# A change to a kernel

A Trainium2 kernel in raw Bass. Each change is traced through the code before it is run; then its result is given, and at the end why.

## The inputs

From the reference program:

~~~python
D_MODEL = 1024
BATCH = 1
SEQ = 256
DEPTH = 2
HEAD_DIM = 64
A_HEADS = 8
A_KV = 2
B_HEADS = 8
B_KV = 2
C_HEADS = 16
D_FF = 2816
GRID_W = 64
Q_BLOCK = 128
WINDOW = 128
NA_KH = 8
NA_KW = 16
ROPE_THETA = 10000.0
EPS = 1e-6
EVEN_IN = (A_HEADS + 2 * A_KV + B_HEADS + 2 * B_KV) * HEAD_DIM
EVEN_OUT = (A_HEADS + B_HEADS) * HEAD_DIM
ODD_IN = 3 * C_HEADS * HEAD_DIM
ODD_OUT = C_HEADS * HEAD_DIM
NEG_INF = -1e30
DEPTH_2 = 1
N_META = 16
BLK = 128
META_BLK = BLK
MLA_HEADS = 6
MLA_Q_RANK = 256
MLA_KV_RANK = 128
MLA_NOPE = 64
MLA_ROPE = 32
MLA_V = 64
DIFF_HEADS = 4
DIFF_QK = 32
DIFF_V = 2 * DIFF_QK
SWA_HEADS = 6
SWA_KV_HEADS = 2
SWA_HD = 64
REL_BUCKETS = 32
REL_MAX_DIST = 128
N_BIAS_HEADS = DIFF_HEADS + SWA_HEADS
D_FF_2 = -(-(8 * D_MODEL) // (3 * 256)) * 256
NEG_INF_2 = -1e30
D_IN = sum(IN_WIDTHS)
IN_OFFSETS = tuple(sum(IN_WIDTHS[:i + 1]) for i in range(len(IN_WIDTHS) - 1))
D_MIX = MLA_HEADS * MLA_V + DIFF_HEADS * DIFF_V + SWA_HEADS * SWA_HD
def setup_inputs(seed=0):
    out = dict(first_inputs(seed))
    for name, value in second_inputs(seed + 1).items():
        if name != "x":
            out[name + "_2"] = value
    return out
def setup_inputs(seed=0):
    import zlib
    import numpy as np
    out = dict(_drawn_inputs(seed))
    spreads = {}
    factors = {'a_q_norm': 5.744,
     'a_k_norm': 6.304,
     'b_sink': 8.0,
     'c_rel_bias': 2.761,
     'attn_norm_2': 3.943,
     'mla_q_norm_2': 8.0,
     'mla_kv_norm_2': 8.0,
     'diff_lambda_2': 64.0,
     'diff_subln_2': 39.177,
     'swa_sinks_2': 43.236,
     'ffn_norm_2': 4.041,
     'final_norm_2': 8.119}
    for name, (base, spread) in spreads.items():
        noise = np.random.default_rng([zlib.crc32(name.encode()), seed]).standard_normal(out[name].shape)
        drawn = base * np.exp(spread * noise) if base else spread * noise
        out[name] = __import__('jax').numpy.asarray(drawn.astype(out[name].dtype))
    for name, factor in factors.items():
        out[name] = (out[name] * factor).astype(out[name].dtype)
    return out
~~~

## The kernel

This version passes the check below. Parts that the changes do not touch are left out, as marked.

~~~python
import math
from contextlib import ExitStack
import numpy as np
import concourse.bass as bass
from concourse import mybir
F32 = mybir.dt.float32
F32R = mybir.dt.float32r
ACT = mybir.ActivationFunctionType
ALU = mybir.AluOpType
AX = mybir.AxisListType
P = 128
D = 1024
SEQ = 256
TT = SEQ // P
KT = D // P
# ... lines 16 to 42 left out
PAIRS = 8
# ... lines 44 to 149 left out
        at = [h in z for z in SWA_PAIRS].index(True)
# ... lines 151 to 181 left out
    return un.u <= ODD_U[-1].u
def is_odd(un):
    return ODD_U[0].u <= un.u <= ODD_U[-1].u
def turn_bank(un):
    return un.t % 2
def diff_bank(pair):
    return 2 + BANK_NO["turned", pair] % 2
def width_of(un, t):
    return SEQ if un.u < len(EVEN_U) + len(ODD_U) else SEEN[t]
IN_HALVES = [FIRST[8] + CHUNK_BLOCK[c] for c in (2, 3)]
def loads_of(n):
    return n // RING + 1 + sum(z <= n and z % RING == n % RING for z in IN_HALVES)
def widths():
    out = []
    for kind, n in STEPS:
        out += [2 * 416 if kind == "second" and 6 <= i < 10 else BLK for i in range(n)]
    return out
def build(nc, a, out):
    ctx = ExitStack()
    with ctx:
        def sb(name, shape, dt=F32):
            return ctx.enter_context(nc.sbuf_tensor("sb_" + name, shape, dt))
        def sem(name):
            return ctx.enter_context(nc.semaphore(name))
# ... lines 206 to 213 stand in the diff
        work = sb("work", [P, TT, WORK])
        mwork = sb("mwork", [P, MWORK])
        qt = sb("qt", [P, 11, SEQ])
        kt = sb("kt", [P, 10, KEYS2])
        prob = sb("prob", [P, N_PB, TT, KEYS2])
        prob_t = sb("prob_t", [P, 2, 3 * SEQ])
        bias_t = sb("bias_t", [P, N_BT, TT, KEYS2])
        const = sb("const", [P, N_CONST])
        small = sb("small", [P, 640])
        ones = sb("ones", [P, P])[:, :]
        gain_rows = sb("gain_rows", [9 * KT, P])[:, :]
        gain_t = sb("gain_t", [P, 10 * KT])[:, :]
        row6 = sb("row6", [P, SEQ])[:, :]
        q_turned = bias_t[:, :, :, :].rearrange("p b t c -> p (b t c)")[:, 0:N_TURNED]
        q_tables = q_turned[:, 0:4 * SEQ].rearrange("p (m s c) -> p m s c", m=2, s=2)
        q_swaps = q_turned[:, 4 * SEQ:4 * SEQ + 2 * P].rearrange("p (m c) -> p m c", m=2)
        of_head = q_turned[:, 4 * SEQ + 2 * P:N_TURNED]
        axial = sb("axial", [P, 2, TT, HD])
        head_gain = sb("head_gain", [P, 2 * HD])
        gain_last = qt[:, 0:4, :].rearrange("p a c -> p (a c)")
        w_kvb = kt[:, 7:10, :].rearrange("p a c -> p (a c)")[:, 0:2 * MLA_H * NOPE]
        onehot = qt[0:32, 0:3, :].rearrange("p a c -> p (a c)")[:, 0:NB_DIST + N_BIAS]
        far_mask = qt[0:N_BIAS, 3:6, :].rearrange("p a c -> p (a c)")[:, 0:NB_DIST]
        dist_bias = kt[0:N_BIAS, 0:4, :].rearrange("p (s a) c -> p s (a c)", s=2)[:, :, 0:NB_DIST]
# ... lines 238 to 240 left out
        gu = ctx.enter_context(nc.psum_tensor("gu", [P, 2, 2, 512], F32))
# ... lines 242 to 249 left out
        halves = flat[:, 0:1024].rearrange("p (b w c) -> p b w c", b=2, w=2)
        sums = flat[:, 1024:2048].rearrange("p (b w c) -> p b w c", b=2, w=2)
        tanhs = flat[:, 2048:2560].rearrange("p (b c) -> p b c", b=2)
        gated = flat[:, 2560:3072].rearrange("p (b c) -> p b c", b=2)
        hidden = flat[:, 3072:3584].rearrange("p (b c) -> p b c", b=2)
        xn = flat[:, 3584:3584 + TT * D].rearrange("p (t c) -> p t c", t=TT)
        x_sq = flat[:, 3584:5632].rearrange("p (b c) -> p b c", b=4)
        rstd_row = flat[:, 6016:6272]
        sq_acc = flat[:, 6272:7296].rearrange("p (b c) -> p b c", b=2)
        row7 = rstd_row
        w_qb = [work[:, 1, 2400:3168], work[:, 0, 2144:2912]]
        rot_table = work[:, 0, 2912:3424]
        kv_latent = work[:, 0, 3424:3424 + KEYS2]
        q_latent = work[:, 1, 3168:3680]
        near_rows = bias_t[:, :, :, :].rearrange("p b t c -> p (b t c)")[:, 0:4 * (2 * ROWS - 1) * GRID_W].rearrange(
            "p (h r c) -> p h r c", h=4, r=2 * ROWS - 1)
        x_rows = bias_t[:, :, :, :].rearrange("p b t c -> p (b t c)")[:, 0:TT * D].rearrange("p (t c) -> p t c", t=TT)
        inner_sq = flat[:, 0:2048].rearrange("p (b c) -> p b c", b=4)
        gain_meta = kt[0:META, 6:10, :].rearrange("p a c -> p (a c)")[:, 0:D]
        def out_pair(kind, pair):
            at = OUT_ORDER[kind].index(pair)
            if at < 3:
                return hid_t[:, at, :, :].rearrange("p s c -> p (s c)")
            if at < 5:
                return out_t[:, at - 3, :]
# ... lines 275 to 280 stand in the diff
            c = 4 * un.out[0] + un.out[1]
            return hrstd[:, c:c + 4:2] if un.out[1] == 0 else hrstd[:, c:c + 3:2]
        def mixed(kind, b):
            if kind == "ffn":
                return y[:, b, :]
            return gu[:, b, 1, :] if b < 2 else y[:, b - 2, :]
        def x_bank(b):
            return x[:, 2 * b:2 * b + 2, :].rearrange("p k c -> p (k c)")
        meta_x, meta_xn = mwork[:, 0:D], mwork[:, D:2 * D]
        sq_sum, mean_sq, rstd = small[:, 0:24], small[:, 24:48], small[:, 48:72]
        hsum, hmean, hrstd = small[:, 72:104], small[:, 104:136], small[:, 136:168]
        neg_max, p_sum, e_sink, p_rcp = (
            small[:, c:c + TT * N_PB].rearrange("p (b t) -> p b t", b=N_PB) for c in range(460, 460 + 4 * TT * N_PB, TT * N_PB))
        sinks, neg_sinks = small[:, 184:198], small[:, 200:214]
        lam_e, lam = small[:, 216:218], small[:, 218:219]
        lam_s = small[:, 220:222]
        minus_half = small[:, 222:223]
        last_means = small[:, 214:216]
        meta_prob = small[:, 512:640].rearrange("p (b h t c) -> p b h t c", b=2, h=2, t=TT)
        lam_in = small[:, 224:352]
        lam_prod = small[:, 352:416]
        q_gain_col, q_gain_swap = small[:, 448:449], small[:, 449:450]
        cq_gain_col, ckv_gain_col = small[:, 456:458], small[:, 458:459]
        r_square, r_scale = small[:, 452:454], small[:, 454:456]
        k_gain, sub_gain = head_gain[:, 0:HD], head_gain[:, HD:2 * HD]
# ... lines 306 to 323 left out
        meta_hi, meta_split, out_squares, out_rstd = sem("meta_hi"), sem("meta_split"), sem("out_squares"), sem("out_rstd")
# ... lines 325 to 328 left out
        meta_ready, job_done, job_copied = sem("meta_ready"), sem("job_done"), sem("job_copied")
# ... lines 330 to 332 left out
        pv_done, out_hi, out_split = sem("pv_done"), sem("out_hi"), sem("out_split")
        last_gain_loaded = sem("last_gain_loaded")
        q_table_loaded, even_row_made, even_row_copied = sem("q_table_loaded"), sem("even_row_made"), sem("even_row_copied")
        raw_copied, swapped, q_half, q_ready = sem("raw_copied"), sem("swapped"), sem("q_half"), sem("q_ready")
# ... lines 337 to 384 left out
        def _(sp):
# ... lines 386 to 423 left out
            for step in PLAN:
                if step[0] == "ffn":
                    ffn_loads(FIRST[step[1]], *FFN_W[step[2]])
                if step[0] == "mix":
# ... lines 428 to 465 left out
                    if step[2] == "odd":
                        for pair in range(PAIRS):
# ... lines 468 to 725 left out
        def _(act):
            def split_hi(n, slot, loads, w=BLK, first=False):
# ... lines 728 to 730 left out
                nc.scalar.activation(w_hi[:, slot, 0:w], w_raw[:, slot, 0:w], ACT.Copy).then_inc(hi_done, 1)
# ... lines 732 to 734 left out
            def norm(j):
# ... lines 736 to 744 left out
                for b in range(4):
                    act.wait_ge(x_updated, 4 * i + b + 1)
                    for k in (2 * b, 2 * b + 1):
                        nc.scalar.activation(act_t[:, k, 0:SEQ], x[:, k, :], ACT.Copy, scale=gain_t[:, g + k:g + k + 1]).then_inc(h_hi, 1)
# ... lines 749 to 762 left out
            def meta_to_hi():
                act.wait_ge(meta_turned, 1)
                src = y[:, 2, 0:KT * META].rearrange("p (k c) -> p k c", k=KT)
                for d in range(2):
                    ins = nc.scalar.activation(meta_v[:, :, d, d, :], src, ACT.Copy)
                ins.then_inc(meta_hi, 1)
            def final_norm():
# ... lines 770 to 779 left out
                nc.scalar.activation(xn[:, 1, 0:512], xn[:, 1, 0:512], ACT.Copy, scale=rstd[:, c + 1:c + 2]).then_inc(low_ready, 1)
                act.wait_ge(low_ready, 1)
                act.dma_start(out[0, P:2 * P, 0:512], xn[:, 1, 0:512]).then_inc(low_stored, 16)
            def copy_half(n, b, w):
                act.wait_ge(block_used, n + 1)
                nc.scalar.activation(halves[:, b, w, :], gu[:, b, w, SEQ:2 * SEQ], ACT.Copy).then_inc(half_copied, 1)
# ... lines 786 to 788 left out
            def hidden_to_hi(tile, n_free, b, h=None):
# ... lines 790 to 792 left out
                nc.scalar.activation(hid_t[:, b if h is None else h, 0, :], hidden[:, b, :], ACT.Copy).then_inc(hidden_hi, 1)
            def ffn(n0, tile0):
# ... lines 795 to 799 left out
                nc.scalar.activation(rstd_row, y[:, 0, 0:SEQ], ACT.Copy).then_inc(row_copied, 1)
# ... lines 801 to 861 left out
            def copy_probs(un):
# ... lines 863 to 866 left out
                elif un.t >= 2:
                    act.wait_ge(pv_done, un.t - 1)
                w = SEQ + P if un.diff else 2 * SEQ
                ins = nc.scalar.activation(prob_t[:, un.t % 2, 0:w], y[:, turn_bank(un), 0:w], ACT.Copy)
                if un.diff:
                    ins = nc.scalar.activation(prob_t[0:META, un.t % 2, 2 * SEQ:], y[0:META, 1 - turn_bank(un), 0:SEQ], ACT.Copy)
                ins.then_inc(probs_t_ready, 1)
            def finish_unit(un):
                if un.diff:
# ... lines 876 to 878 left out
                    nc.scalar.activation(dst, y[:, 2 + out_bank(un), 0:P].rearrange("p (t c) -> p t c", t=TT), ACT.Copy).then_inc(diff_copied, 1)
                elif un.u in PAIR_NO:
                    act.wait_ge(pv_done, un.t + 1)
                    nc.scalar.activation(out_of(un)[:, 0:SEQ], y[:, 2 + out_bank(un), 0:SEQ], ACT.Copy).then_inc(out_hi, 1)
            def odd_attention(n):
                for j in range(-2, PAIRS):
                    if j >= 1:
                        finish_unit(ODD_U[2 * j - 1])
                    if j < PAIRS - 2:
                        split_any(n)
                    if j == PAIRS - 1:
# ... lines 890 to 894 left out
                    if -1 <= j < PAIRS - 1:
                        exp(ODD_U[2 * j + 2])
                        exp(ODD_U[2 * j + 3])
                    if j < PAIRS - 2:
# ... lines 899 to 902 left out
            def latent_copy(step):
                act.wait_ge(latent_made, step + 1)
                bank = gu[:, latent_bank(step), 1, :]
                if step == 0:
                    for k in range(2):
                        ins = nc.scalar.activation(q_latent[:, k * SEQ:(k + 1) * SEQ], bank[:, k * SEQ:(k + 1) * SEQ], ACT.Copy,
                                                   scale=cq_gain_col[:, k:k + 1])
                elif step == 1:
                    ins = nc.scalar.activation(kv_latent, bank[:, 0:KEYS2], ACT.Copy, scale=ckv_gain_col)
                elif step == 2:
                    ins = nc.scalar.activation(kt[:, 6, :], bank[:, 0:KEYS2], ACT.Copy)
                elif step == 3:
                    ins = nc.scalar.activation(qt[:, 5:7, :], bank.rearrange("p (a c) -> p a c", a=2), ACT.Copy, scale=QK ** -0.5)
                elif step == 5:
                    ins = nc.scalar.activation(qt[:, 7, :], bank[:, 0:SEQ], ACT.Copy, scale=QK ** -0.5)
                elif step in (7, 8, 9):
                    ins = nc.scalar.activation(kt[:, step - 4, :], bank[:, 0:KEYS2], ACT.Copy)
                elif step in (10, 11):
                    ins = nc.scalar.activation(wcol(step - 10, S_V, MLA_H * HD), bank[:, 0:MLA_H * HD], ACT.Copy)
                else:
                    ins = nc.scalar.activation(mwork[0:MROWS, M_V:M_V + MLA_H * HD], bank[0:MROWS, 0:MLA_H * HD], ACT.Copy)
                ins.then_inc(latent_copied, 1)
            def exchange(c0, w, src):
                nc.scalar.activation(mwork[32:MROWS, c0:c0 + w], src[0:32, :], ACT.Copy)
                return nc.scalar.activation(mwork[0:32, c0:c0 + w], src[32:MROWS, :], ACT.Copy)
            def second_mix(n0):
# ... lines 929 to 938 left out
                for t in range(TT):
                    ins = nc.scalar.activation(wcol(t, S_DK, 512), gu[:, 0, t, :], ACT.Copy, scale=over_rms[t])
# ... lines 941 to 943 left out
                nc.scalar.activation(row7, y[:, 0, 0:SEQ], ACT.Copy)
                nc.scalar.activation(row6, y[:, 0, SEQ:2 * SEQ], ACT.Copy).then_inc(rows_copied, 1)
                split(5)
                for c in range(2):
                    act.wait_ge(k_turned, c + 1)
                    nc.scalar.activation(kt[:, c, :], y[:, 2 + c, 0:KEYS2], ACT.Copy).then_inc(k_copied, 1)
# ... lines 950 to 953 left out
                for j, pair in enumerate(SECOND_PAIRS):
# ... lines 955 to 958 left out
                    if j == 1:
# ... lines 960 to 963 left out
                        for t in range(TT):
                            ins = nc.scalar.activation(wcol(t, S_CQ, 416), gu[:, t, 1, 0:416], ACT.Copy, scale=over_rms[t])
                        ins.then_inc(proj_ready, 1)
                    if j == 2:
                        act.wait_ge(block_used, n0 + 12)
                        exchange(M_SK, 256, gu[:, 0, 1, 0:256]).then_inc(meta_exchanged, 1)
                        for t in range(TT):
                            ins = nc.scalar.activation(wcol(t, S_SK, 256), gu[:, 1, 1, t * SEQ:(t + 1) * SEQ], ACT.Copy, scale=over_rms[t])
                        ins.then_inc(proj_ready, 1)
                    if j == 3:
                        act.wait_ge(k_turned, 3)
                        nc.scalar.activation(kt[:, 2, :], gu[:, 1, 1, 0:KEYS2], ACT.Copy).then_inc(k_copied, 1)
# ... lines 976 to 985 left out
                    if j == 6:
                        for i in range(2):
                            act.wait_ge(diff_turned, i + 1)
                            nc.scalar.activation(out_pair("second", 3 + i)[:, 0:SEQ], y[:, diff_bank(i), 0:SEQ], ACT.Copy).then_inc(diff_hi, 1)
# ... lines 990 to 1006 left out
                    finish_unit(un)
                for k in range(1, KT - 2):
                    split(IN2_BLOCKS + k)
            def even_mix(n0):
                t0 = RSTD_COL[1]
                over_rms = [rstd[:, t0 + t:t0 + t + 1] for t in range(TT)]
                split_any(n0 + AHEAD)
                meta_to_hi()
                split_any(n0 + AHEAD + 1)
                act.wait_ge(rstd_ready, INDEX[1] + 1)
                act.wait_ge(block_used, n0 + 2)
                for t in range(TT):
                    ins = nc.scalar.activation(wcol(t, 2 * P, 2 * P), gu[:, 1, 0, t * SEQ:(t + 1) * SEQ], ACT.Copy, scale=over_rms[t])
                ins.then_inc(proj_ready, 1)
                act.wait_ge(even_row_made, 1)
                nc.scalar.activation(row6, y[:, 0, 0:SEQ], ACT.Copy).then_inc(even_row_copied, 1)
                split_any(n0 + AHEAD + 2)
                act.wait_ge(lam_sums, 1)
                nc.scalar.activation(lam_e, lam_s, ACT.Exp).then_inc(lam_exp, 1)
                split_any(n0 + AHEAD + 3)
                act.wait_ge(block_used, n0 + 4)
                for t in range(TT):
                    ins = nc.scalar.activation(wcol(t, 0, 2 * P), gu[:, 0, 0, t * SEQ:(t + 1) * SEQ], ACT.Copy, scale=over_rms[t])
                ins.then_inc(proj_ready, 1)
                def raw(c):
# ... lines 1032 to 1038 stand in the diff
                def split(c):
                    split_any(n0 + AHEAD + 4 + c)
                def keys(i):
# ... lines 1042 to 1048 stand in the diff
                for t in range(TT):
                    ins = nc.scalar.activation(wcol(t, E_SQ), wcol(t, 0), ACT.Square)
                ins.then_inc(keys_squared, 1)
                split(0)
                raw(1)
                split(1)
                exp(EVEN_U[0])
                exp(EVEN_U[1])
                raw(2)
                split(2)
                for j in range(PAIRS):
                    copy_probs(EVEN_U[2 * j])
                    copy_probs(EVEN_U[2 * j + 1])
                    if j + 1 < PAIRS:
                        exp(EVEN_U[2 * j + 2])
                        exp(EVEN_U[2 * j + 3])
                    if j + 3 < PAIRS:
                        raw(j + 3)
                    if j == 2:
                        keys(1)
                    finish_unit(EVEN_U[2 * j + 1])
                    if j + 3 <= PAIRS:
                        split(j + 3)
                for k in range(1, KT - 2):
                    split_any(n0 + AHEAD + 12 + k)
            def mix(kind, n0):
                if kind == "even":
                    even_mix(n0)
                    return
                if kind == "second":
                    second_mix(n0)
                    return
                _, groups, _, units, g0 = MIX[kind]
                n = n0 + AHEAD
                t0 = RSTD_COL[NORM_OF[kind]]
                over_rms = [rstd[:, t0 + t:t0 + t + 1] for t in range(TT)]
                for j, (c0, w) in enumerate(groups):
                    for c in range(4):
                        split_any(n)
                        n += 1
                    if j == 0:
                        act.wait_ge(rstd_ready, INDEX[NORM_OF[kind]] + 1)
                    act.wait_ge(block_used, n0 + 4 * j + 4)
                    to = c0 if kind != "odd" else c0 - 2 * D
                    for t in range(TT):
                        ins = nc.scalar.activation(wcol(t, to, w), gu[:, j % 2, t, 0:w], ACT.Copy, scale=over_rms[t])
                    ins.then_inc(proj_ready, 1)
                    if kind == "odd" and j == 0:
                        act.wait_ge(odd_row_made, 1)
                        nc.scalar.activation(row6, y[:, 0, 0:SEQ], ACT.Copy).then_inc(odd_row_copied, 1)
# ... lines 1099 to 1111 left out
            nc.scalar.activation(small[:, 223:224], ones[:, 0:1], ACT.Copy)
# ... lines 1113 to 1127 left out
        def _(dve):
# ... lines 1129 to 1163 left out
            def to_lo(j, b):
                i, g = INDEX[j], GAIN_COL[j]
                for k in (2 * b, 2 * b + 1):
                    dve.wait_ge(h_hi, 8 * i + k + 1)
                    nc.vector.scalar_tensor_tensor(out=act_t[:, k, SEQ:], in0=x[:, k, :], scalar=gain_t[:, g + k:g + k + 1],
                                                   in1=act_t[:, k, 0:SEQ].bitcast(F32), op0=ALU.mult, op1=ALU.subtract).then_inc(h_split, 1)
# ... lines 1170 to 1221 left out
            def meta_to_lo():
# ... lines 1223 to 1226 left out
                ins.then_inc(meta_split, 1)
            def final_norm():
# ... lines 1229 to 1233 left out
                for h in range(2):
                    cols = slice(h * 512, (h + 1) * 512)
                    dve.wait_ge(last_squares, h + 1)
                    nc.vector.tensor_tensor(xn[:, 1, cols], y[:, 2 + h, :], gain_last[:, cols], ALU.mult).then_inc(last_gained, 1)
# ... lines 1238 to 1327 left out
            def even_groups(n0):
                def split(i):
                    split_any(n0 + AHEAD + i)
                def query(c):
                    m = c // 4
                    dve.wait_ge(raw_copied, c + 1)
                    if c >= 1:
                        dve.wait_ge(q_ready, c)
                    nc.vector.scalar_tensor_tensor(out=work[:, 0, E_Q1:E_Q1 + SEQ], in0=raw_q(c),
                                                   scalar=q_gain_col if m else HD ** -0.5, in1=q_tables[:, m, 0, :],
                                                   op0=ALU.mult, op1=ALU.mult).then_inc(q_half, 1)
                def turn_query(c):
                    m = c // 4
                    dve.wait_ge(swapped, c + 1)
                    if m:
                        at = 4 * (c - 4)
                        nc.vector.tensor_copy(hsum[:, at:at + 4], gu[:, 1, 1, SEQ:SEQ + 4]).then_inc(head_sums, 1)
                    chain(nc.vector.scalar_tensor_tensor(out=work[:, 0, E_Q2:E_Q2 + SEQ], in0=gu[:, 1, 1, 0:SEQ],
                                                         scalar=q_gain_swap if m else HD ** -0.5, in1=q_tables[:, m, 1, :],
                                                         op0=ALU.mult, op1=ALU.mult))
                    dve.wait_ge(q_half, c + 1)
                    nc.vector.tensor_tensor(qt[:, (c + 4) % 8, :], work[:, 0, E_Q1:E_Q1 + SEQ], work[:, 0, E_Q2:E_Q2 + SEQ],
                                            ALU.add).then_inc(q_ready, 1)
                split(0)
                meta_to_lo()
                sinks_lambda_distances()
                dve.wait_ge(proj_ready, 1)
                rope_b(2 * P, 2, key_copies(E_KDUP + 256)).then_inc(prep_done, 1)
                dve.wait_ge(even_row_copied, 1)
                dve.wait_ge(q_table_loaded, 16)
                for s in range(2):
                    ins = nc.vector.tensor_tensor(q_tables[:, 0, s, :], q_tables[:, 0, s, :], row6, ALU.mult)
                chain(ins)
                split(1)
                split(2)
                query(0)
                split(3)
                turn_query(0)
                query(1)
                dve.wait_ge(keys_squared, 1)
                head_sums_of(E_SQ, 2, 16)
                scores(EVEN_U[0])
                scores(EVEN_U[1])
                turn_query(1)
                normalise(EVEN_U[0])
                normalise(EVEN_U[1])
                query(2)
                for j in range(PAIRS):
                    if j + 1 < PAIRS:
                        scores(EVEN_U[2 * j + 2])
                        scores(EVEN_U[2 * j + 3])
                    if j + 2 < PAIRS:
                        turn_query(j + 2)
                    if j + 3 <= PAIRS:
                        split(j + 4 + min(j, 2))
                    if j + 1 < PAIRS:
                        normalise(EVEN_U[2 * j + 2])
                        normalise(EVEN_U[2 * j + 3])
                    if j + 3 < PAIRS:
                        query(j + 3)
                    pair_lo(EVEN_U[2 * j + 1])
                    if j < 2:
                        split(2 * j + 5)
                    if j + 3 == PAIRS:
                        split(j + 7)
            def chunk_out(c, n0):
                dve.wait_ge(block_used, n0 + CHUNK_BLOCK[c] + 1)
                nc.vector.scalar_tensor_tensor(out=qt[:, c, :], in0=gu[:, CHUNK_BANK[c], 1, 0:SEQ], scalar=(DQK if c < 2 else HD) ** -0.5,
                                               in1=row7, op0=ALU.mult, op1=ALU.mult).then_inc(chunk_ready, 1)
            def turn_rot(i):
                step, rows = LATENT_ROTS[i], (P, 64)[i]
                dve.wait_ge(latent_made, step + 1)
                dve.wait_ge(w_qb_loaded, 16 * 9)
                tmp = mwork[0:rows, M_ROT:M_ROT + 2 * SEQ]
                chain(nc.vector.scalar_tensor_tensor(out=tmp, in0=gu[0:rows, latent_bank(step), 1, :], scalar=QK ** -0.5,
                                                     in1=rot_table[0:rows, :], op0=ALU.mult, op1=ALU.mult))
                nc.vector.tensor_tensor(qt[0:rows, 8 + i, :], tmp[:, 0:SEQ], tmp[:, SEQ:], ALU.add).then_inc(rot_copied, 1)
            def copy_second_probs(j):
                first, un = SECOND_PAIRS[j]
                if un.diff:
                    return
                dve.wait_ge(probs_turned, un.t + 1)
                dve.wait_ge(pv_done, first.t)
                nc.vector.tensor_copy(prob_t[:, un.t % 2, 0:2 * SEQ], y[:, turn_bank(un), :]).then_inc(probs_t_ready, 1)
            def second_mix(n0):
# ... lines 1413 to 1540 left out
            def to_heads(c, n0):
                dve.wait_ge(block_used, n0 + 9 + c)
                dst = (qt if c % 2 == 0 else kt)[:, c // 2, 0:SEQ]
                nc.vector.scalar_tensor_tensor(out=dst, in0=gu[:, c % 2, 1, 0:SEQ], scalar=HD ** -0.5 if c % 2 == 0 else 1.0,
                                               in1=row6, op0=ALU.mult, op1=ALU.mult).then_inc(qk_ready, 1)
            def odd_attention(n0, n):
                dve.wait_ge(odd_row_copied, 1)
                for j in range(-2, PAIRS):
                    if j >= 1:
                        pair_lo(ODD_U[2 * j - 1])
                    if j < PAIRS - 2:
                        to_heads(2 * j + 4, n0)
                        split_any(n)
                    if -1 <= j < PAIRS - 1:
# ... lines 1555 to 1558 left out
                    if j == PAIRS - 2:
                        split_any(n)
                        n += 1
                    if j < PAIRS - 2:
# ... lines 1563 to 1655 left out
        def _(pe):
# ... lines 1657 to 1680 left out
            def first_tile(n, j):
                i = INDEX[j]
                for k in range(KT):
                    pe.wait_ge(h_split, 8 * i + k + 1)
                    for w in range(2):
# ... lines 1686 to 1688 left out
                        cols = slice(k * P, (k + 1) * P)
# ... lines 1690 to 1692 left out
                        for q, (part, width) in enumerate(parts):
                            ins = nc.tensor.matmul(gu[:, 0, w, 0:width], part[:, s, cols], act_t[:, k, 0:width],
# ... lines 1695 to 1697 left out
            def opening_tile():
                for k, w in [(0, 0), (1, 0), (0, 1), (1, 1)] + [(k, w) for k in range(2, KT) for w in range(2)]:
                    pe.wait_ge(h_split, k + 1)
                    pe.wait_ge(hi_done, w + 1)
                    nc.tensor.matmul(gu[:, 0, w, :], w_hi[:, w, k * P:(k + 1) * P], act_t[:, k, :], start=(k == 0), stop=False)
                for w in range(2):
                    pe.wait_ge(lo_done, w + 1)
                    for k in range(KT):
                        ins = nc.tensor.matmul(gu[:, 0, w, 0:SEQ], w_lo[:, w, k * P:(k + 1) * P], act_t[:, k, 0:SEQ], start=False, stop=(k == KT - 1))
                    ins.then_inc(block_used, 1)
            def gate_up(n, slot, tile, b, between=None):
                for w in range(2):
# ... lines 1710 to 1713 left out
                    for k in range(KT):
                        if between and (w, k) == (0, KT - 2):
                            between()
                        cols = slice(k * P, (k + 1) * P)
# ... lines 1718 to 1720 left out
                        for i, (part, width) in enumerate(parts):
                            ins = nc.tensor.matmul(gu[:, b, w, 0:width], part[:, s, cols], act_t[:, k, 0:width],
                                                   start=(k == 0 and i == 0), stop=(k == KT - 1 and i == 1))
                    ins.then_inc(block_used, 1)
            def cols_block(n, slot, rhs_hi, rhs_lo, first):
                s = slot % RING
                pe.wait_ge(lo_done, n + 1)
                for b in range(4):
                    for c in range(2):
                        cols = slice((2 * b + c) * P, (2 * b + c + 1) * P)
                        for i, (part, rhs) in enumerate(((w_hi, rhs_hi), (w_hi, rhs_lo), (w_lo, rhs_hi))):
                            ins = nc.tensor.matmul(y[:, b, c * SEQ:(c + 1) * SEQ], part[:, s, cols], rhs,
                                                   start=(first and c == 0 and i == 0), stop=False, skip_group_check=True)
                ins.then_inc(block_used, 1)
            def out_ready(kind, at):
                if kind == "second" and OUT_ORDER[kind][at] in (3, 4):
                    pe.wait_ge(diff_split, OUT_ORDER[kind][at] - 2)
                elif kind == "second":
# ... lines 1739 to 1741 left out
            def half_block(n, kind, at, banks):
# ... lines 1743 to 1746 left out
                for b in banks:
                    for c in range(2):
                        cols = slice((2 * b + c) * P, (2 * b + c + 1) * P)
                        for i, (part, rhs) in enumerate(((w_hi, z[:, 0:SEQ]), (w_hi, z[:, SEQ:]), (w_lo, z[:, 0:SEQ]))):
                            ins = nc.tensor.matmul(mixed(kind, b)[:, c * SEQ:(c + 1) * SEQ], part[:, s, cols], rhs,
# ... lines 1752 to 1754 left out
            def last_cols(n, parts, order, done, kind="ffn"):
                waited = []
                for f, b in order:
# ... lines 1758 to 1764 left out
                    for c in range(2):
                        cols = slice((2 * b + c) * P, (2 * b + c + 1) * P)
                        for i, (part, rhs) in enumerate(((w_hi, rhs_hi), (w_hi, rhs_lo), (w_lo, rhs_hi))):
                            ins = nc.tensor.matmul(mixed(kind, b)[:, c * SEQ:(c + 1) * SEQ], part[:, s, cols], rhs,
# ... lines 1769 to 1773 left out
            def last_rows(n, parts, done):
                for t in range(TT):
                    tok = slice(t * P, (t + 1) * P)
                    for f, (lhs_hi, lhs_lo) in enumerate(parts):
# ... lines 1778 to 1782 left out
                        for i, (lhs, part) in enumerate(((lhs_hi, w_hi), (lhs_hi, w_lo), (lhs_lo, w_hi))):
                            for h in range(2 if t == 0 else 1):
                                ins = nc.tensor.matmul(y[:, 2 * t + h, :], lhs[:, tok], part[:, s, h * 512:(h + 1) * 512],
# ... lines 1786 to 1788 left out
                for f, (lhs_hi, lhs_lo) in enumerate(parts):
                    s = (n + f) % RING
                    for i, (lhs, part) in enumerate(((lhs_hi, w_hi), (lhs_hi, w_lo), (lhs_lo, w_hi))):
                        ins = nc.tensor.matmul(y[:, 3, :], lhs[:, P:2 * P], part[:, s, 512:1024],
                                               start=False, stop=(f == len(parts) - 1 and i == 2), skip_group_check=True)
                    ins.then_inc(block_used, 1)
            def rows_block(n, slot, lhs_hi, lhs_lo):
                s = slot % RING
                pe.wait_ge(lo_done, n + 1)
                for t in range(TT):
                    tok = slice(t * P, (t + 1) * P)
                    for i, (lhs, part) in enumerate(((lhs_hi, w_hi), (lhs_hi, w_lo), (lhs_lo, w_hi))):
                        for h in range(2):
                            ins = nc.tensor.matmul(y[:, 2 * t + h, :], lhs[:, tok], part[:, s, h * 512:(h + 1) * 512],
# ... lines 1803 to 1858 left out
            def project(kind, n0, j):
                _, groups, _, _, g0 = MIX[kind]
                for g, (c0, w) in enumerate(groups):
                    if g >= 2:
                        pe.wait_ge(proj_ready, g0 + g - 1)
                    for q in range(4):
# ... lines 1865 to 1867 left out
                        for kk in range(2):
# ... lines 1869 to 1871 left out
                            for t in range(TT):
                                hi = act_t[:, k, t * P:(t + 1) * P]
                                lo = act_t[:, k, SEQ + t * P:SEQ + (t + 1) * P]
                                for i, (lhs, part) in enumerate(((hi, w_hi), (hi, w_lo), (lo, w_hi))):
                                    ins = nc.tensor.matmul(gu[:, g % 2, t, 0:w], lhs, part[:, s, kk * w:(kk + 1) * w],
# ... lines 1877 to 1887 left out
            def second_rows(n0, first, blocks, w, tokens, metas, free=()):
# ... lines 1889 to 1891 left out
                for q in range(blocks):
# ... lines 1893 to 1895 left out
                    for kk in range(per):
# ... lines 1897 to 1899 left out
                        for t in range(TT):
                            hi = act_t[:, k, t * P:(t + 1) * P]
                            lo = act_t[:, k, SEQ + t * P:SEQ + (t + 1) * P]
                            dst, fresh = tokens[t]
                            for i, (lhs, part) in enumerate(((hi, w_hi), (hi, w_lo), (lo, w_hi))):
                                ins = nc.tensor.matmul(dst, lhs, part[:, s, kk * w:(kk + 1) * w],
# ... lines 1906 to 1908 left out
                    for kk in range(per):
                        k = per * q + kk
                        both = meta_t[:, k * 4 * META:k * 4 * META + MROWS]
                        for dst, fresh, c0 in metas:
                            for i, part in enumerate((w_hi, w_lo)):
                                ins = nc.tensor.matmul(dst, both, part[:, s, kk * w + c0:kk * w + c0 + dst.shape[1]],
# ... lines 1915 to 1917 left out
            def second_chunk(c, n0):
# ... lines 1919 to 1929 left out
                for k in range(KT):
                    cols = slice(k * P, (k + 1) * P)
                    hi, lo = act_t[:, k, 0:SEQ], act_t[:, k, SEQ:]
                    for i, (part, rhs) in enumerate(((w_hi, hi), (w_hi, lo), (w_lo, hi))):
                        ins = nc.tensor.matmul(gu[:, CHUNK_BANK[c], 1, 0:SEQ], part[:, s, cols], rhs,
# ... lines 1935 to 1940 left out
            def second_scores(j):
# ... lines 1942 to 1945 left out
                elif j < 7:
# ... lines 1947 to 1953 left out
                for t in range(TT):
                    for un in pair:
                        rows = slice(un.base, un.base + un.rows)
                        ins = nc.tensor.matmul(gu[:, un.u % 2, 0, score_cols(un, t)], qt[rows, un.q, t * P:(t + 1) * P],
                                               kt[rows, un.k, 0:SEEN[t]], start=(t == 0), stop=(un.rot is None), skip_group_check=True)
                        if un.rot is None and t == TT - 1:
                            ins.then_inc(scores_ready, 1)
                if pair[0].rot is not None:
                    for t in range(TT):
                        for un in pair:
                            rows = slice(un.rot[1], un.rot[1] + ROT)
                            ins = nc.tensor.matmul(gu[:, un.u % 2, 0, score_cols(un, t)], qt[rows, un.rot[0], t * P:(t + 1) * P],
                                                   kt[rows, 6, 0:SEEN[t]], start=False, stop=True, skip_group_check=True)
# ... lines 1967 to 2012 left out
            def latent(step):
# ... lines 2014 to 2016 left out
                elif step - 2 in LATENT_COPIES:
# ... lines 2018 to 2022 left out
                elif step < 7:
# ... lines 2024 to 2032 left out
                elif step == 1:
                    ins = second_keys(bank, S_CKV, M_CKV)
                elif step == 2:
                    ins = second_keys(bank, S_KRR, M_KRR)
                elif step < 7:
# ... lines 2038 to 2044 left out
                elif step < 10:
# ... lines 2046 to 2053 left out
            def odd_chunk(c, n0):
# ... lines 2055 to 2061 left out
                for k in range(KT):
                    cols = slice(k * P, (k + 1) * P)
                    hi, lo = act_t[:, k, 0:SEQ], act_t[:, k, SEQ:]
                    for i, (part, rhs) in enumerate(((w_hi, hi), (w_hi, lo), (w_lo, hi))):
                        ins = nc.tensor.matmul(gu[:, c % 2, 1, 0:SEQ], part[:, s, cols], rhs,
                                               start=(k == 0 and i == 0), stop=(k == KT - 1 and i == 2))
                ins.then_inc(block_used, 1)
            def pair_scores(units):
# ... lines 2070 to 2075 left out
                for t in range(TT):
                    for un in units:
                        rows = slice(un.base, un.base + un.rows)
                        ins = nc.tensor.matmul(gu[:, un.u % 2, 0, t * SEQ:(t + 1) * SEQ], qt[rows, un.q, t * P:(t + 1) * P],
                                               kt[rows, un.k, 0:SEQ], start=(t == 0), stop=True, skip_group_check=True)
# ... lines 2081 to 2102 left out
            def odd_attention(n0):
                pair = lambda j: ODD_U[2 * j:2 * j + 2]
                for j in range(-2, PAIRS):
                    if j >= 1:
                        pair_values(pair(j - 1))
                    if j < PAIRS - 2:
                        odd_chunk(2 * j + 4, n0)
                    if -1 <= j < PAIRS - 1:
                        pe.wait_ge(qk_ready, 2 * j + 4)
                        pair_scores(pair(j + 1))
                    if j == PAIRS - 2:
                        half_block(n0 + 24, "odd", 0, (0, 1))
                        half_block(n0 + 24, "odd", 1, (0, 1))
                    if j == PAIRS - 1:
# ... lines 2117 to 2121 left out
                    if j < PAIRS - 2:
                        odd_chunk(2 * j + 5, n0)
                    if j == PAIRS - 2:
                        half_block(n0 + 24, "odd", 2, (0, 1))
                half_block(n0 + 24, "odd", 5, (0, 1))
                pair_values(pair(PAIRS - 1))
            def even_rows(n0, g):
                for q in range(2):
# ... lines 2130 to 2132 left out
                    for kk in range(4):
                        k = 4 * q + kk
                        if g == 0:
                            pe.wait_ge(h_split, 8 * INDEX[1] + k + 1)
                        for t in range(TT):
                            hi = act_t[:, k, t * P:(t + 1) * P]
                            lo = act_t[:, k, SEQ + t * P:SEQ + (t + 1) * P]
                            for i, (lhs, part) in enumerate(((hi, w_hi), (hi, w_lo), (lo, w_hi))):
                                ins = nc.tensor.matmul(gu[:, 1 - g, 0, t * SEQ:(t + 1) * SEQ], lhs, part[:, s, kk * SEQ:(kk + 1) * SEQ],
                                                       start=(k == 0 and t == 0 and i == 0), stop=(k == KT - 1 and i == 2), skip_group_check=True)
                        if kk == 3:
                            ins.then_inc(block_used, 1)
                        if (g, q, kk) == (0, 1, 1):
                            column_sums(1)
                        if (g, q, kk) == (1, 0, 1):
                            row_of_rstd()
                    if (g, q) == (0, 0):
                        distance_biases()
                        meta_transposes()
            def row_of_rstd():
                c = RSTD_COL[1]
                pe.wait_ge(rstd_ready, INDEX[1] + 1)
                for t in range(TT):
                    ins = nc.tensor.matmul(y[:, 0, t * P:(t + 1) * P], rstd[:, c + t:c + t + 1].broadcast_to([P, P]), ident,
                                           start=True, stop=True)
                ins.then_inc(even_row_made, 1)
            def even_query(c, n0, between=None):
# ... lines 2160 to 2166 stand in the diff
                        between()
# ... lines 2168 to 2180 stand in the diff
                                       start=True, stop=True, skip_group_check=True)
                if c >= 4:
                    for t in range(TT):
                        ins = nc.tensor.matmul(gu[:, 1, 1, SEQ + 2 * t:SEQ + 2 * t + 2], work[:, 0, E_QSQ + t * P:E_QSQ + (t + 1) * P], of_head,
                                               start=False, stop=True, skip_group_check=True)
# ... lines 2186 to 2196 stand in the diff
                pair = lambda j: EVEN_U[2 * j:2 * j + 2]
                def scores_of(j):
                    pe.wait_ge(proj_ready, 2)
                    pe.wait_ge(job_copied, 1 if j < 4 else 2)
                    pe.wait_ge(q_ready, j + 1)
                    pair_scores(pair(j))
                even_rows(n0, 0)
                even_rows(n0, 1)
                turn_keys(0)
                even_query(0, n0)
                even_query(1, n0, lambda: swap_query(0))
                pe.wait_ge(dist_ready, 1)
                pe.wait_ge(meta_split, 1)
                pe.wait_ge(even_row_copied, 1)
                scores_of(0)
                swap_query(1)
                even_query(2, n0)
                for j in range(PAIRS):
                    if j + 1 < PAIRS:
                        scores_of(j + 1)
                    if j + 2 < PAIRS:
                        swap_query(j + 2)
                    if j == PAIRS - 1:
                        half_block(n0 + 12, "even", 4, (0, 1))
                    for un in pair(j):
                        pair_turn(un)
                    if j + 3 < PAIRS:
                        even_query(j + 3, n0)
                    if j == 5:
                        pe.wait_ge(raw_copied, PAIRS)
                        half_block(n0 + 12, "even", 0, (0,))
                        half_block(n0 + 12, "even", 1, (0,))
                        pe.wait_ge(q_ready, PAIRS)
                        half_block(n0 + 12, "even", 0, (1,))
                        half_block(n0 + 12, "even", 1, (1,))
                    if j > 5:
                        for at in {6: (2, 3), 7: (5,)}[j]:
                            half_block(n0 + 12, "even", at, (0, 1))
                    if j == 2:
                        turn_keys(1)
                    pair_values(pair(j))
            def values_of(un, c, rows=slice(0, META)):
                kind, *z = un.v
                c0, m0 = {"e": (P + 256 * z[0], 0), "o": (0, 0), "d": (S_DV, M_DV), "s": (S_SV, M_SV),
                          "m": (S_V, M_V)}[kind]
                c0, m0 = c0 + HD * z[-1], m0 + HD * z[-1]
                return work[:, c, c0:c0 + HD] if c < 2 else mwork[rows, m0:m0 + HD]
            bank_waits, diff_bank_wait, last_user = {}, {}, {}
            for un in ALL_UNITS:
                if un.u == DIFF_BEFORE:
                    for pair in range(2):
                        bank = BANK_NO["turned", pair] % 2
                        diff_bank_wait[pair] = last_user[bank]
                        last_user[bank] = (diff_split, pair + 1)
                if un.t is None:
                    continue
                bank = out_bank(un)
                waits = []
                if un.u not in PAIR_NO and bank in last_user:
                    waits.append(last_user[bank])
                if un.diff:
                    last_user[bank] = (diff_copied, un.diff[0] + 1)
                elif un.u in PAIR_NO:
                    last_user[bank] = (out_split, PAIR_NO[un.u] + 1)
                bank_waits[un.t] = waits
            def turn_diff(pair):
                pe.wait_ge(diff_scaled, 1)
# ... lines 2264 to 2267 left out
            def second_mix(n0):
                used = MIX["second"][4]
                pe.wait_ge(meta_split, 1)
# ... lines 2271 to 2288 left out
                keys = second_rows(n0, 10, 2, 256, [(gu[:, 1, 1, t * SEQ:(t + 1) * SEQ], t == 0) for t in range(TT)],
                                   [(gu[0:MROWS, 0, 1, 0:256], True, 0)], [(proj_ready, used + 2), (meta_ready, 2)])
                next(latents)
                for j in range(len(SECOND_PAIRS)):
# ... lines 2293 to 2296 left out
                    if j == 2:
                        next(keys)
# ... lines 2299 to 2315 left out
                    if j == 1:
                        next(keys)
# ... lines 2318 to 2385 left out
~~~

## The check

Each version is built for the chip and then run in the instruction-level simulator with its race detector on. The run must end, and the outputs must be finite and agree with the reference within bounds. A version can fail by a data race, a semaphore race, a deadlock, NaN or inf, wrong values, a read of memory that it has not written, or a refusal by the build. The simulator fills memory that was never written with NaN and refuses most reads of bytes that still belong to an earlier tile.

## Change 1, to the kernel above

~~~diff
--- before.py
+++ after.py
@@ -206,8 +206,8 @@
         w_raw = sb("w_raw", [P, RING, BLK])
         w_hi = sb("w_hi", [P, RING, BLK], F32R)
         w_lo = sb("w_lo", [P, RING, BLK], F32R)
+        act_t = sb("act_t", [P, KT, 2 * SEQ], F32R)
         meta_t = sb("meta_t", [P, KT * 4 * META + META], F32R)
-        act_t = sb("act_t", [P, KT, 2 * SEQ], F32R)
         hid_t = sb("hid_t", [P, 3, 2, SEQ], F32R)
         out_t = sb("out_t", [P, 2, 2 * SEQ], F32R)
         x = sb("x", [P, KT, SEQ])
@@ -275,6 +275,10 @@
             return act_t[:, at, :]
         def out_of(un):
             return out_pair("odd" if is_odd(un) else "even" if in_pairs(un) else "second", un.out[0])
+        def turned_keys(i):
+            return gu[:, 1, 1, :].rearrange("p (a c) -> p a c", a=2) if i == 0 else y[:, 2:4, SEQ:2 * SEQ]
+        def query_bank(c):
+            return y[:, 2, SEQ:2 * SEQ] if c == 0 else gu[:, 0, 1, 0:SEQ]
         def raw_q(c):
             return work[:, 0, E_RAW + SEQ * (c % 2):E_RAW + SEQ * (c % 2) + SEQ]
         def query_scale(un):
@@ -1032,7 +1036,7 @@
                     act.wait_ge(block_used, n0 + 4 + c + 1)
                     if c >= 2:
                         act.wait_ge(q_half, c - 1)
-                    ins = nc.scalar.activation(raw_q(c), gu[:, 0, 1, 0:SEQ], ACT.Copy)
+                    ins = nc.scalar.activation(raw_q(c), query_bank(c), ACT.Copy)
                     if c >= 4:
                         ins = nc.scalar.activation(work[:, 0, E_QSQ:E_QSQ + SEQ], gu[:, 0, 1, 0:SEQ], ACT.Square)
                     ins.then_inc(raw_copied, 1)
@@ -1042,7 +1046,7 @@
                     act.wait_ge(job_done, i + 1)
                     act.wait_ge(dist_stored, 16)
                     at = 2 - 2 * i
-                    nc.scalar.activation(kt[:, at:at + 2, 0:SEQ], gu[:, 1, 1, :].rearrange("p (a c) -> p a c", a=2), ACT.Copy).then_inc(job_copied, 1)
+                    nc.scalar.activation(kt[:, at:at + 2, 0:SEQ], turned_keys(i), ACT.Copy).then_inc(job_copied, 1)
                 keys(0)
                 raw(0)
                 act.wait_ge(proj_ready, 2)
@@ -2160,7 +2164,7 @@
                 n = n0 + 4 + c
                 s = n % RING
                 pe.wait_ge(lo_done, n + 1)
-                if c:
+                if c >= 2:
                     pe.wait_ge(raw_copied, c)
                 for k in range(KT):
                     if between and k == KT // 2:
@@ -2168,13 +2172,13 @@
                     cols = slice(k * P, (k + 1) * P)
                     hi, lo = act_t[:, k, 0:SEQ], act_t[:, k, SEQ:]
                     for i, (part, rhs) in enumerate(((w_hi, hi), (w_hi, lo), (w_lo, hi))):
-                        ins = nc.tensor.matmul(gu[:, 0, 1, 0:SEQ], part[:, s, cols], rhs,
+                        ins = nc.tensor.matmul(query_bank(c), part[:, s, cols], rhs,
                                                start=(k == 0 and i == 0), stop=(k == KT - 1 and i == 2))
                 ins.then_inc(block_used, 1)
             def swap_query(c):
                 pe.wait_ge(q_table_loaded, 16)
                 pe.wait_ge(raw_copied, c + 1)
-                pe.wait_ge(job_copied, 1 if c < 5 else 2)
+                pe.wait_ge(job_copied, 1)
                 if c:
                     pe.wait_ge(q_ready, c)
                 ins = nc.tensor.matmul(gu[:, 1, 1, 0:SEQ], q_swaps[:, c // 4, :], raw_q(c),
@@ -2186,11 +2190,9 @@
                 ins.then_inc(swapped, 1)
             def turn_keys(i):
                 pe.wait_ge(prep_done, i + 1)
-                if i:
-                    pe.wait_ge(q_ready, 5)
                 for v in range(2):
                     for t in range(TT):
-                        ins = nc.tensor.transpose(gu[:, 1, 1, v * SEQ + t * P:v * SEQ + (t + 1) * P],
+                        ins = nc.tensor.transpose(turned_keys(i)[:, v, t * P:(t + 1) * P],
                                                   wcol(t, E_KDUP + 256 * (1 - i) + P * v), ident)
                 ins.then_inc(job_done, 1)
             def even_mix(n0):
~~~

### Trace

1. Hunks in order.
 - Buffers: `act_t` and `meta_t` change allocation order; shapes and dtypes stay the same.
 - Helpers: `turned_keys(0)` is the old `gu[:, 1, 1, :]`, and `turned_keys(1)` is `y[:, 2:4, SEQ:2 * SEQ]`, the upper halves of two banks. `query_bank(0)` is `y[:, 2, SEQ:2 * SEQ]`, and the others keep `gu[:, 0, 1, 0:SEQ]`.
 - ACT `raw(c)`: reads `query_bank(c)`.
 - ACT `keys(i)`: reads `turned_keys(i)`.
 - PE `even_query`: the `raw_copied` wait now begins at c = 2, and the destination is `query_bank(c)`.
 - PE `swap_query`: waits for `job_copied` 1 only.
 - PE `turn_keys`: loses `q_ready >= 5`, and its transposes go to `turned_keys(i)`.

2. Buffer swap. `meta_t` is 8*4*16+16 = 528 words, or 2112 bytes per partition, a multiple of 32. The total does not change. The printed views slice each tensor by its own name, so the order has no visible effect.

3. Operand shapes. `turned_keys(1)` is [128, 2, 256]. Indexing `[:, v, t*P:(t+1)*P]` gives [128, 128] inside one bank, so each transpose stays in a bank. The ACT copy to `kt[:, 0:2, 0:SEQ]` is [128, 2, 256] on both sides. Its source spans two PSUM banks, and the Trainium skill's advanced-details page says one instruction may read several banks. For i = 0 the rearranged view gives the old addresses. Every operand is legal.

4. Is bank y2 free when `even_query(0)` starts there? `meta_to_hi` reads `y[:, 2, 0:128]` on ACT, and `meta_to_lo` follows on DVE. PE waits for `meta_split` only after `even_query(1)`. However, `turn_keys(0)` comes first and waits for `prep_done` 1. DVE gives that after `meta_to_lo()`, through `rope_b(2 * P, ...)`, and it also needs `proj_ready` 1, which ACT gives after `meta_to_hi()`. The wait `pe.wait_ge(prep_done, i + 1)` therefore closes the meta readers. The body of `distance_biases` is left out, and its banks cannot be named.

5. Is `even_query(1)` safe without `raw_copied` 1? It writes gu[0,1], while `raw(0)` reads y2. The old `even_query(0)` wrote gu[0,1] at an earlier point with no further wait, so an earlier user of gu[0,1] gets no less time now. `even_query(2)` waits for `raw_copied` 2, so `raw(1)` has read gu[0,1]. A middle case, c = 5, waits for 5, which is `raw(4)`. The last, c = 7, waits for 7, which is `raw(6)`. These agree.
 Can the first `pair_values` hit y2 while `raw(0)` reads? `swap_query(0)` waits for `raw_copied` 1 inside `even_query(1)`, long before it. That is ordered.

6. Swap bank gu[1,1]. `swap_query(0)` waits for `job_copied` 1, so `keys(0)` has finished its read. For c >= 1 the wait `q_ready >= c` says `turn_query(c-1)` has read the bank. Key job 1 no longer uses this bank, so dropping `job_copied` 2 from c = 5, 6, 7 leaves no hazard in gu[1,1]. `scores_of(4)` still waits for `job_copied` 2 before it reads `kt[:, 0:2]`. The data path of the keys holds.

7. The new home of job 1: who uses banks y2 and y3 around PE trip j = 2? `finish_unit` reads `y[:, 2 + out_bank(un), 0:SEQ]` on ACT, and `pair_values` fills that region. `pair_lo` follows it on DVE, with its body left out. The bytes are columns 0 to 255, disjoint from 256 to 511, but the banks are shared. `out_bank` is left out too, yet job 1 covers both y2 and y3, and the bank table gives pairs a bank indexed above 2, so one of the two is hit either way.

8. Before `turn_keys(1)`: is `finish_unit(U3)` ordered ahead of it? PE trip 1 ends with `pair_values(pair(1))`. PE trip 2 runs:
 - `scores_of(3)`, with `q_ready` 4;
 - `swap_query(4)`, with `raw_copied` 5 and `q_ready` 4;
 - `pair_turn(U4)` and `pair_turn(U5)`;
 - `even_query(5)`, with `raw_copied` 5;
 - `turn_keys(1)`, with `prep_done` 2.
 ACT trip 1 is `copy_probs(U2)`, `copy_probs(U3)`, `exp(U4)`, `exp(U5)`, `raw(4)`, then `finish_unit(U3)`. So `raw_copied` 5 is given just before the bank read. DVE trip 1 has `turn_query(3)` for `q_ready` 4 and `normalise(U4)`, `normalise(U5)`, all before `pair_lo(U3)`. The removed `q_ready >= 5` came from `turn_query(4)` in DVE trip 2, after `pair_lo(U3)`. It was the printed wait that put pair 1's readers ahead of key job 1. The giver of `prep_done` 2 is left out, as is the body of `pair_turn`. In the printed lines nothing else orders them.

9. After `turn_keys(1)`: is ACT's `keys(1)` ordered against `pair_values(pair(2))`? PE issues those values right after the transposes. ACT trip 2 is `copy_probs(U4)`, `copy_probs(U5)`, `exp(U6)`, `exp(U7)`, `raw(5)`, `keys(1)`, `finish_unit(U5)`. The values need the turned probabilities, which `probs_t_ready` reports from the two `copy_probs`, before `keys(1)`. The bank table gives the pair's first unit `last_user[bank]`, an `out_split` count of an earlier pair, and it has no entry for `job_copied`. Hence PE may write y2 or y3 in columns 0 to 255 while `keys(1)` reads both banks. The next wait for `job_copied` 2 is in `scores_of(4)`, one PE trip later and behind these values.

10. Does the disjoint half excuse it? The PSUM page of the Trainium skill says a TensorE write and a ScalarE read of one bank and quadrant collide even at disjoint columns, and that guarding goes by bank and quadrant. All 128 partitions are used here, so every quadrant is shared. Columns 256 to 511 keep their data through the start flag, since only bits are cleared. Wrong sums are therefore not the issue; the bank conflict is.

11. Deadlock check: `turn_keys(1)` now needs less, and `keys(1)` needs `job_done` 2 from it. PE does not wait for `job_copied` 2 before giving it. There is no cycle.

12. Weighing: the gu moves, shapes and values hold. Two bank overlaps stand open: `keys(1)` against `pair_values(pair(2))`, and `turn_keys(1)` against pair 1's readers. The one before the transposes is met first, while the one after is the plainer. Both are bank conflicts between engines that no printed semaphore orders. Doubt remains over the omitted waits in `pair_values` and over whether a run really meets the overlap. The forecast is a race report in a y bank.

Verdict before the run: it fails with a data race (chance of passing: 30 in 100).

### Result

The version failed with a data race.

~~~text
PsumBankConflict: PSUM bank conflict (core 0): PE WRITE(y) and the earlier DVE READ(y) both use PSUM bank 7, partitions 0-31, and nothing orders them: the earlier instruction is DVE instruction #356 and engine PE is only synchronized with DVE instructions through #354.
Prior Instruction I-3004 : DVE TensorTensor wait:S[out_hi]>=2 out=[dt.float32r@sb_hid_t_set+768:[[1536, 128], [1, 256]]] in=[dt.float32@y_set+1536:[[2048, 128], [1, 256]], dt.float32@sb_hid_t_set+512:[[1536, 128], [1, 256]]] op=AluOpType.subtract  update:S[out_split]++1
Current Instruction I-5794 :  PE Matmult out=[dt.float32@y_set+1792:[[2048, 128], [1, 128]]] in=[dt.float32@sb_const_set:[[1952, 128], [1, 128]], dt.float32@sb_work_set+896:[[7744, 128], [1, 128]]] start_tensor_calc=True stop_tensor_calc=True is_transpose=True tile_size=(128, 128) tile_position=(0, 0) 
~~~

## Trying a fix

Step 8 found this overlap: current PE I-5794 is a `turn_keys(1)` transpose at y+1792, bank 7, and prior DVE I-3004 is pair 1's `pair_lo`, at y+1536. `out_split` 2 supplies the order. Step 9's `keys(1)` overlap is mended too.

~~~diff
--- before.py
+++ after.py
@@ -2191,4 +2191,6 @@
             def turn_keys(i):
                 pe.wait_ge(prep_done, i + 1)
+                if i:
+                    pe.wait_ge(out_split, 2)
                 for v in range(2):
                     for t in range(TT):
@@ -2237,4 +2239,5 @@
                     if j == 2:
                         turn_keys(1)
+                        pe.wait_ge(job_copied, 2)
                     pair_values(pair(j))
             def values_of(un, c, rows=slice(0, META)):
~~~

Both banks' earlier readers finish before the transposes, and `keys(1)` finishes its copy before pair 2's values enter either bank. The new waits need pair 1's values, issued a trip earlier, and `exp(EVEN_U[6])`, `exp(EVEN_U[7])` and `raw(5)`, whose printed inputs precede them on PE. The risk is a left-out wait that closes a cycle, or another bank overlap in the opening queries, but the failing run already got past those. A pass is likely. Chance of passing: 86 in 100.

The patched version passed the check.

The pass confirms that `out_split` 2 closes the reported bank conflict and that neither wait deadlocks; the patched version was not run on a chip. It cures the fault and keeps the change. No run had the first wait without `pe.wait_ge(job_copied, 2)`, so none shows that the second is needed. It gives up the overlap of `keys(1)` with pair 2's values, holds PE behind `exp(EVEN_U[6])`, `exp(EVEN_U[7])` and `raw(5)`, and makes the wait for 2 in `scores_of` redundant.

## Why change 1 failed

The deciding rule, in the message and on the PSUM page of the Trainium skill, is that two engines are ordered by bank and quadrant, not by address. Before the change, key job 1 used `gu[:, 1, 1, :]`, so its transposes never met pair 1's readers in the y banks, and `q_ready` 5 stood before them as well. On a chip an actual overlap raises `PSUM_COLLISION` and spoils reads (not run).

The trace in hindsight. Steps 8 and 10 decided it, and both hold. One clause of step 7 is false: it says that the bank table gives pairs a bank indexed above 2. The printed table only takes `out_bank(un)`, and the `2 +` stands in `finish_unit`, so an index of 2 is not excluded. Its conclusion, that one of y2 and y3 is hit, is borne out by the message.

Steps 7 and 8 rested on the left-out `out_bank`, `pair_lo` and `pair_turn`; the message settles that pair 1's reader is in y3 and that no unseen wait orders it. The second overlap, step 9's `keys(1)` against `pair_values(pair(2))`, was reported by no run and leans on the left-out `pair_values`. The patched version orders it in any case.

To carry over. When a PSUM result moves to another bank, even to a free half of it, list every access that another engine makes to the same bank and quadrants, before and after the new accesses. For each, find the wait that orders the two.
